# A change to a kernel

A Trainium2 kernel in Tile. Each change is traced through the code before it is run; then its result is given, and at the end why.

## The inputs

From the reference program:

~~~python
D_MODEL = 1024
BATCH = 1
SEQ = 256
DEPTH = 2
GRID_W = 64
CTX_LEN = 256
HEAD_DIM = 64
ATTN_WIDTH = D_MODEL // 2
N_Q_HEADS = ATTN_WIDTH // HEAD_DIM
N_KV_HEADS = N_Q_HEADS // 4
GQA_GROUP = N_Q_HEADS // N_KV_HEADS
KV_WIDTH = N_KV_HEADS * HEAD_DIM
POOL_WINDOWS = (2, 4, 8, 16)
N_POOL_GROUPS = len(POOL_WINDOWS)
POOL_WIDTH = D_MODEL // 4
POOL_GROUP = POOL_WIDTH // N_POOL_GROUPS
N_FOURIER_GROUPS = 4
FOURIER_WIDTH = D_MODEL // 4
FOURIER_GROUP = FOURIER_WIDTH // N_FOURIER_GROUPS
MIX_WIDTH = ATTN_WIDTH + POOL_WIDTH + FOURIER_WIDTH
Q_END = ATTN_WIDTH
K_END = Q_END + KV_WIDTH
KV_END = K_END + KV_WIDTH
POOL_END = KV_END + POOL_WIDTH
IN_WIDTH = POOL_END + FOURIER_WIDTH
D_FF = -(-8 * D_MODEL // (3 * 256)) * 256
Q_BLOCK = 128
ROPE_THETA = 10000.0
EPS = 1e-6
DEPTH_2 = 1
D_MIX = D_MODEL
D_ATT = D_MIX // 2
ATT_HEAD_DIM = 64
ATT_HEADS = D_ATT // ATT_HEAD_DIM
D_MLSTM = D_MIX - D_ATT
MLSTM_HEADS = 4
MLSTM_HEAD_DIM = D_MLSTM // MLSTM_HEADS
def setup_inputs(seed=0):
    out = dict(first_inputs(seed))
    for name, value in second_inputs(seed + 1).items():
        if name != "x":
            out[name + "_2"] = value
    return out
def setup_inputs(seed=0):
    import zlib
    import numpy as np
    out = dict(_drawn_inputs(seed))
    spreads = {}
    factors = {'b_ada': 2.732,
     'g_mix': 4.772,
     'g_ffn': 2.847,
     'q_gain': 8.0,
     'k_gain': 8.0,
     'pool_scale': 6.508,
     'b_ada_2': 3.596,
     'norm1_g_2': 8.0,
     'conv_b_2': 64.0,
     'attn_out_g_2': 8.0,
     'mlstm_out_g_2': 8.0,
     'norm2_g_2': 8.0,
     'b_rg_2': 8.0,
     'b_re_2': 34.337,
     'norm_f_g_2': 8.755}
    for name, (base, spread) in spreads.items():
        noise = np.random.default_rng([zlib.crc32(name.encode()), seed]).standard_normal(out[name].shape)
        drawn = base * np.exp(spread * noise) if base else spread * noise
        out[name] = jnp.asarray(drawn.astype(out[name].dtype))
    for name, factor in factors.items():
        out[name] = (out[name] * factor).astype(out[name].dtype)
    return out
~~~

## The kernel

This version passes the check below. Parts that the changes do not touch are left out, as marked.

~~~python
from contextlib import ExitStack
import concourse.bass as bass
import concourse.tile as tile
from concourse import mybir
from concourse.bass import ds
from concourse._compat import with_exitstack
F32 = mybir.dt.float32
F32R = mybir.dt.float32r
I32 = mybir.dt.int32
AF = mybir.ActivationFunctionType
OP = mybir.AluOpType
AX = mybir.AxisListType
PSUM = bass.MemoryType.PSUM
D = 1024
KD = 8
FF = 22
FBLK = ((0, 8), (8, 7), (15, 7))
EPS = 1e-6
DEPTH = 2
CAP = 32
TWO_PI = (6.28125, 0.0019350051879882812, 3.019916050561733e-07)
INV_2PI = 0.15915494309189535
HALF_PI = 1.5707963267948966
PI_IN = 3.1415925
MAGIC = 12582912.0
COLS = {}
_n = 0
for _name, _w in (
    [(f"b_ada{l}", 48) for l in range(DEPTH)]
    + [(f"g_mix{l}", 8) for l in range(DEPTH)]
    + [(f"g_ffn{l}", 8) for l in range(DEPTH)]
    + [(f"q_gain{l}", 1) for l in range(DEPTH)]
    + [(f"k_gain{l}", 1) for l in range(DEPTH)]
    + [(f"pool_scale{l}", 2) for l in range(DEPTH)]
    + [("b_ada2", 48), ("norm1_g", 8), ("norm2_g", 8), ("norm_f_g", 8), ("conv_w", 32), ("conv_b", 8),
       ("attn_g", 4), ("mlstm_g", 4), ("b_gate", 1), ("invf", 1), ("sign", 1)]
):
    COLS[_name] = (_n, _w)
    _n += _w
NCOLS = _n
@with_exitstack
def network(ctx: ExitStack, tc: tile.TileContext, a, out, dbg=None):
    nc = tc.nc
    PE, ACT, DVE, POOL = nc.tensor, nc.scalar, nc.vector, nc.gpsimd
    cst = ctx.enter_context(tc.tile_pool(name="cst", bufs=1))
    rawp = ctx.enter_context(tc.tile_pool(name="rawp", bufs=6))
    psum = ctx.enter_context(tc.tile_pool(name="psum", bufs=1, space=PSUM))
    def load(name, shape, dtype=F32):
        t = cst.tile(shape, dtype, name=name + "_sb", tag=name)
        nc.sync.dma_start(t, a[name])
        return t
    silu_c = load("cvec", [128, 2, KD, 32])
    cols = load("cols", [128, NCOLS])
    ident = load("ident", [128, 128])
    headsel = load("headsel", [128, 2])
    res = cst.tile([128, KD, 256], F32, name="res")
    def r_(k, s):
        return (res if s == 0 else resc)[:, k]
    onescol = cst.tile([128, 1], F32, name="onescol")
    POOL.memset(onescol, 1.0)
    acc2 = cst.tile([128, 256], F32, name="acc2")
    mhalf = cst.tile([128, 16], F32, name="mhalf")
    POOL.memset(mhalf, -0.5)
    def col(name, i=0, n=None):
        o, w = COLS[name]
        return cols[:, o + i:o + i + (n or 1)]
    def colv(name):
        o, w = COLS[name]
        return cols[:, o:o + w]
    raws, turn = [rawp] * 6, [0]
    def more_raw(name, n):
        p = ctx.enter_context(tc.tile_pool(name=name, bufs=n))
        t = turn[0] % len(raws)
        raws[:] = raws[t:] + raws[:t] + [p] * n
        turn[0] = 0
    def raw_load(src, n):
        pool = raws[turn[0] % len(raws)]
        turn[0] += 1
        t = pool.tile([128, 2048], F32, name="raw", tag="raw")
        nc.sync.dma_start(t[:, :n], src)
        return t
    def psmm():
        return psum.tile([128, 512], F32, name="mm", tag="mm", bufs=3)
    def pstp():
        return psum.tile([128, 512], F32, name="tp", tag="tp", bufs=2)
    ACT.activation(silu_c, silu_c, AF.Silu)
    mod = [cst.tile([128, 48, 2], F32, name=f"mod{i}") for i in range(3)]
    def ada(i, j, pool):
        ps = psum.tile([128, 512], F32, name="ada", tag="ada")
        cv = silu_c[:, 0 if i < 2 else 1]
        for u in range(2):
            w = raw_load(a["w_ada"][i, j, u], 2048)
            for g in range(4):
                PE.matmul(ps[32 * g:32 * g + 32, :], cv[:, 4 * u + g, :], w[:, 512 * g:512 * g + 512],
                          start=u == 0, stop=u == 1)
        r = pool.tile([128, 512], F32, name="adar", tag="adar", bufs=1)
        ACT.activation(r, ps, AF.Copy)
        pt = pstp()
        for q in range(4):
            PE.transpose(pt[:, 128 * q:128 * q + 128], r[:, 128 * q:128 * q + 128], ident)
        v = mod[i][:, 4 * j:4 * j + 4, :]
        DVE.reduce_sum(out=v, in_=pt.rearrange("p (q g c) -> p q c g", q=4, g=4)[:, :, 0:2, :], axis=AX.X)
        b = col(f"b_ada{i}", 4 * j, 4)
        DVE.tensor_tensor(out=v, in0=v, in1=b[:, :, None].to_broadcast([128, 4, 2]), op=OP.add)
    def ada_dve(i, j, pool):
        nv = 2 if i < 2 else 1
        accs = [pool.tile([128, 512], F32, name=f"dv{c}", tag=f"dv{c}", bufs=1) for c in range(nv)]
        for u in range(2):
            w = raw_load(a["w_ada"][i, j, u], 2048)
            for g in range(4):
                for c, ac in enumerate(accs):
                    sc, ws = silu_c[:, 0 if i < 2 else 1, 4 * u + g, c:c + 1], w[:, 512 * g:512 * g + 512]
                    if u + g == 0:
                        DVE.tensor_scalar(ac, ws, sc, None, op0=OP.mult)
                    else:
                        DVE.scalar_tensor_tensor(ac, ws, sc, ac, op0=OP.mult, op1=OP.add)
        for c, ac in enumerate(accs):
            pt = pstp()
            for q in range(4):
                PE.transpose(pt[:, 128 * q:128 * q + 128], ac[:, 128 * q:128 * q + 128], ident)
            v = mod[i][:, 4 * j:4 * j + 4, c]
            DVE.reduce_sum(out=v, in_=pt.rearrange("p (q t) -> p q t", q=4), axis=AX.X)
            DVE.tensor_tensor(out=v, in0=v, in1=col(f"b_ada{i}", 4 * j, 4), op=OP.add)
    def scale_half(t, i, sec, gname, h):
        s = slice(4 * h, 4 * h + 4)
        DVE.scalar_tensor_tensor(t[:, s], mod[i][:, 8 * sec + 4 * h:8 * sec + 4 * h + 4, :], 1.0,
                                 colv(gname)[:, s, None].to_broadcast([128, 4, 2]), op0=OP.add, op1=OP.mult)
    def scale_cols(i, sec, gname):
        t = cst.tile([128, KD, 2], F32, name=f"A{i}_{sec}")
        for h in range(2):
            scale_half(t, i, sec, gname, h)
        return t
    def split(p, raw, n):
        wh = p.wp.tile([128, 1024], F32R, name="wh", tag="wh")
        wl = p.wp.tile([128, 1024], F32R, name="wl", tag="wl")
        ACT.activation(wh[:, :n], raw, AF.Copy)
        p.count += 1
        eng = POOL if p.share and p.count % p.share == 0 else DVE
        eng.tensor_tensor(out=wl[:, :n], in0=raw, in1=wh[:, :n], op=OP.subtract)
        return wh, wl
    def linear(p, raw, kc, hh, hl, n, first=0):
        wh, wl = split(p, raw, kc * 128)
        ps = psmm()
        for kk in range(kc):
            k = (kk + first) % kc
            s = slice(128 * k, 128 * k + 128)
            for i, (w, h) in enumerate(((wh, hh), (wh, hl), (wl, hh))):
                PE.matmul(ps[:, :n], w[:, s], h[k][:, :n],
                          start=kk == 0 and i == 0, stop=kk == kc - 1 and i == 2)
        return ps
    def rstd_bc(p, acc, n):
        nt = n // 128
        pt = pstp()
        for c in range(nt):
            PE.matmul(pt[:, c:c + 1], acc[:, 128 * c:128 * c + 128], onescol, start=True, stop=True)
        ms = p.wk.tile([128, 4], F32, name="ms")
        DVE.tensor_scalar(ms[:, :nt], pt[:, :nt], 1.0 / D, EPS, op0=OP.mult, op1=OP.add)
        rs = p.wk.tile([128, 4], F32, name="rs")
        POOL.tensor_tensor(out=rs[:, :nt], in0=ms[:, :nt], in1=mhalf[:, :nt], op=OP.pow)
        bc = pstp()
        for c in range(nt):
            PE.transpose(bc[:, 128 * c:128 * c + 128], rs[:, c:c + 1].to_broadcast([128, 128]), ident)
        return bc
    def sq_acc(p, acc, k, parts):
        c = slice(256 * parts[0], 256 * parts[-1] + 256)
        sq = acc if k == 0 else p.wk.tile([128, p.n], F32, name="sq", tag="sq", bufs=2)
        for s in parts:
            ACT.activation(sq[:, 256 * s:256 * s + 256], r_(k, s), AF.Square)
        if k:
            DVE.tensor_tensor(out=acc[:, c], in0=acc[:, c], in1=sq[:, c], op=OP.add)
    def new_acc(p):
        return p.wk.tile([128, p.n], F32, name="acc", tag="acc", bufs=1)
    def htiles(p):
        return (p.hp.tile([128, p.n], F32R, name="hh", tag="hh"), p.hp.tile([128, p.n], F32R, name="hl", tag="hl"))
    def modulated(p, acc, n, A, i, sec, mid=None):
        bc = rstd_bc(p, acc, n)
        hh, hl = [], []
        for k in range(KD):
            if k == 4 and mid:
                mid()
            t = p.wk.tile([128, p.n], F32, name="t", tag="t")
            h1, h2 = htiles(p)
            for s in range(n // 256):
                c = slice(256 * s, 256 * s + 256)
                sh = mod[i][:, 8 * sec + k, s:s + 1]
                DVE.scalar_tensor_tensor(t[:, c], r_(k, s), A[:, k, s:s + 1], bc[:, c], op0=OP.mult, op1=OP.mult)
                ACT.activation(h1[:, c], t[:, c], AF.Identity, bias=sh)
                DVE.scalar_tensor_tensor(h2[:, c], t[:, c], sh, h1[:, c], op0=OP.add, op1=OP.subtract)
            hh.append(h1)
            hl.append(h2)
        return hh, hl
    def split_act(p, src, n, scale=None, dst=None):
        h1, h2 = dst or htiles(p)
        if scale is None:
            ACT.activation(h1[:, :n], src, AF.Copy)
            DVE.tensor_tensor(out=h2[:, :n], in0=src, in1=h1[:, :n], op=OP.subtract)
        else:
            ACT.activation(h1[:, :n], src, AF.Copy, scale=scale)
            DVE.scalar_tensor_tensor(h2[:, :n], src, scale, h1[:, :n], op0=OP.mult, op1=OP.subtract)
        return h1, h2
    todo = [(i, j) for i in range(3) for j in (0, 2, 1, *range(3, 12))]
    def fill(p, n, last=99, how=ada):
        for _ in range(n):
            if todo and todo[0] < (last, 0):
                how(*todo.pop(0), p.wk)
    class Pools:
        share = count = 0
    with ExitStack() as b1:
        hp = b1.enter_context(tc.tile_pool(name="hp", bufs=8))
        ap_ = b1.enter_context(tc.tile_pool(name="actp", bufs=20))
        wp = b1.enter_context(tc.tile_pool(name="wp", bufs=3))
        wk = b1.enter_context(tc.tile_pool(name="wk", bufs=2))
        c1 = b1.enter_context(tc.tile_pool(name="c1", bufs=1))
        resc = c1.tile([128, KD, 256], F32, name="resc")
        def load1(name, shape, src=None):
            t = c1.tile(shape, F32, name=name + "_sb", tag=name)
            nc.sync.dma_start(t, a[name] if src is None else src)
            return t
        P1 = Pools()
        P1.hp, P1.wp, P1.wk, P1.n = hp, wp, wk, 512
        nc.sync.dma_start(res, a["xT"])
        nc.sync.dma_start(resc, a["ctxT"])
        acc = new_acc(P1)
        for s in range(2):
            for k in range(KD):
                sq_acc(P1, acc, k, (s,))
        fill(P1, 2)
        A1 = cst.tile([128, KD, 2], F32, name="A0_1")
        scale_half(A1, 0, 1, "g_mix0", 0)
        first = []
        def second():
            first.append(raw_load(a["w_in"][0, 0], 2048))
            fill(P1, 2)
            scale_half(A1, 0, 1, "g_mix0", 1)
        hh, hl = modulated(P1, acc, 512, A1, 0, 0, second)
        for l in range(DEPTH):
            n = 512 if l == 0 else 256
            ns = n // 256
            if l:
                hh, hl = modulated(P1, acc, 512, scale_cols(l, 1, f"g_mix{l}"), l, 0)
                fill(P1, 2)
            if dbg is not None and f"h{l}" in dbg:
                for k in range(KD):
                    nc.sync.dma_start(dbg[f"h{l}"][:, k], hh[k].bitcast(F32))
            def project(u):
                raw = first.pop() if first else raw_load(a["w_in"][l, u], 2048)
                for e in range(2):
                    i = 2 * u + e
                    m = 512 if i in (0, 1) else n
                    yield i, m, linear(P1, raw[:, 1024 * e:1024 * e + 1024], KD, hh, hl, m)
            def head_norm(ps, m, gain):
                t = ap_.tile([128, 512], F32, name="qt", tag="a")
                sq = wk.tile([128, 512], F32, name="sq")
                ACT.activation(t[:, :m], ps[:, :m], AF.Copy)
                ACT.activation(sq[:, :m], ps[:, :m], AF.Square)
                mc = m // 128
                pt = pstp()
                for c in range(mc):
                    PE.matmul(pt[:, 2 * c:2 * c + 2], sq[:, 128 * c:128 * c + 128], headsel, start=True, stop=True)
                st = wk.tile([128, 2, 8], F32, name="st")
                DVE.tensor_scalar(st[:, 0, :2 * mc], pt[:, :2 * mc], EPS, None, op0=OP.add)
                POOL.tensor_tensor(out=st[:, 1, :2 * mc], in0=st[:, 0, :2 * mc], in1=mhalf[:, :2 * mc], op=OP.pow)
                return t, st, m, gain
            def head_norm2(t, st, m, gain):
                mc = m // 128
                stw = wk.tile([128, 4, 128], F32, name="stw", tag="sq")
                DVE.tensor_copy(stw[:, :mc].rearrange("p a (b c) -> p a b c", b=2),
                                st[:, 1, :2 * mc].rearrange("p (a b) -> p a b", b=2)[:, :, :, None]
                                .to_broadcast([128, mc, 2, 64]))
                bc = pstp()
                for c in range(mc):
                    PE.transpose(bc[:, 128 * c:128 * c + 128], stw[:, c], ident)
                DVE.scalar_tensor_tensor(t[:, :m], t[:, :m], gain, bc[:, :m], op0=OP.mult, op1=OP.mult)
                sw = wk.tile([128, 256], F32, name="sw")
                DVE.stream_shuffle(sw, t[:, :256], [(x + 16) % 32 for x in range(32)])
                DVE.tensor_tensor(out=sw, in0=sw, in1=ropec[:, 1], op=OP.mult)
                DVE.tensor_tensor(out=t[:, :256], in0=t[:, :256], in1=ropec[:, 0], op=OP.mult)
                DVE.tensor_tensor(out=t[:, :256], in0=t[:, :256], in1=sw, op=OP.add)
                return t
            qT, pend = [], []
            for u in range(3):
                for i, m, ps in project(u):
                    if i == 1 and l == 0:
                        ropec = load1("ropec", [128, 2, 256])
                        dftc = load1("dftc", [128, 256])
                        dftt = load1("dftt", [128, 4, 256])
                        icnt = load1("icnt", [128, 2, 256])
                        upad = c1.tile([128, 2, 2, 272], F32, name="upad")
                        POOL.memset(upad, 0.0)
                    if pend:
                        qT.append(head_norm2(*pend.pop()))
                    if i == 1:
                        vT = ap_.tile([128, 512], F32, name="vT", tag="a")
                        ACT.activation(vT, ps, AF.Copy)
                        pt = pstp()
                        for c in range(4):
                            PE.transpose(pt[:, 128 * c:128 * c + 128], vT[:, 128 * c:128 * c + 128], ident)
                        vtok = ap_.tile([128, 512], F32, name="vtok", tag="a")
                        DVE.tensor_copy(vtok, pt)
                    else:
                        pend.append(head_norm(ps, m, col(f"q_gain{l}" if i else f"k_gain{l}")))
            wpool = load1("wpool", [128, 2, 128], a["wpool"][l])
            wfour = load1("wfour", [128, 2, 128], a["wfour"][l])
            for i, m, ps in project(3):
                if pend:
                    qT.append(head_norm2(*pend.pop()))
                for s in range(ns):
                    ACT.activation(upad[:, i - 6, s, 8:264], ps[:, 256 * s:256 * s + 256], AF.Copy)
            kT = qT.pop(0)
            mh, ml = [None] * KD, [None] * KD
            for i in range(4):
                po = psmm()
                for s in range(ns):
                    nk = 512 if s == 0 else 256
                    k0 = 0 if s == 0 else 256
                    PT = {}
                    for b in range(2):
                        r = slice(64 * b, 64 * b + 64)
                        pT = [ap_.tile([128, 2, 256], F32, name="pT", tag="a") for _ in range(nk // 256)]
                        for t in range(2):
                            sc = psum.tile([128, 512], F32, name="sc", tag="sc", bufs=2)
                            q0 = 256 * s + 128 * t
                            PE.matmul(sc[:, :nk], qT[i][r, q0:q0 + 128], kT[r, k0:k0 + nk], start=True, stop=True)
                            mx = wk.tile([128, 4], F32, name="mx", bufs=4)
                            DVE.reduce_max(out=mx[:, 0:1], in_=sc[:, :nk], axis=AX.X)
                            DVE.tensor_scalar(mx[:, 1:2], mx[:, 0:1], -0.125, None, op0=OP.mult)
                            p = wk.tile([128, 512], F32, name="p")
                            ACT.activation(p[:, :nk], sc[:, :nk], AF.Exp, bias=mx[:, 1:2], scale=0.125,
                                           accum_out=mx[:, 2:3])
                            DVE.reciprocal(mx[:, 3:4], mx[:, 2:3])
                            DVE.tensor_scalar(p[:, :nk], p[:, :nk], mx[:, 3:4], None, op0=OP.mult)
                            pt = pstp()
                            for c in range(nk // 128):
                                PE.transpose(pt[:, 128 * c:128 * c + 128], p[:, 128 * c:128 * c + 128], ident)
                            for c in range(nk // 256):
                                ACT.activation(pT[c][:, :, 128 * t:128 * t + 128],
                                               pt[:, 256 * c:256 * c + 256].rearrange("p (c q) -> p c q", q=128),
                                               AF.Copy)
                        PT[b] = pT
                    for c in range(nk // 128):
                        for b in range(2):
                            vc = k0 // 128 + c
                            PE.matmul(po[64 * b:64 * b + 64, 256 * s:256 * s + 256],
                                      vtok[:, 128 * vc + 64 * b:128 * vc + 64 * b + 64], PT[b][c // 2][:, c % 2, :],
                                      start=c == 0, stop=c == nk // 128 - 1)
                dst = [ap_.tile([128, 512], F32R, name="ma", tag="a") for _ in range(2)]
                mh[i], ml[i] = split_act(P1, po[:, :n], n, dst=dst)
                fill(P1, 2 - l)
            uf = []
            for i, m, ps in project(4):
                t = ap_.tile([128, 512], F32, name="uf", tag="a")
                ACT.activation(t[:, :n], ps[:, :n], AF.Copy)
                uf.append(t)
            for z in range(2):
                d = wk.tile([128, 2, 256], F32, name="pd", tag="t")
                s2 = wk.tile([128, 2, 272], F32, name="s2", tag="p")
                s4 = wk.tile([128, 2, 272], F32, name="s4", tag="p")
                U = upad[:, z]
                DVE.tensor_tensor(out=s2[:, :ns, 1:272], in0=U[:, :ns, 0:271], in1=U[:, :ns, 1:272], op=OP.add)
                DVE.tensor_tensor(out=s4[:, :ns, 2:271], in0=s2[:, :ns, 1:270], in1=s2[:, :ns, 3:272], op=OP.add)
                lo, hi = s2, s4
                if z == 1:
                    DVE.tensor_tensor(out=s2[:, :ns, 4:269], in0=s4[:, :ns, 2:267], in1=s4[:, :ns, 6:271], op=OP.add)
                    DVE.tensor_tensor(out=s4[:, :ns, 8:265], in0=s2[:, :ns, 4:261], in1=s2[:, :ns, 12:269], op=OP.add)
                for r, src in ((slice(0, 64), lo), (slice(64, 128), hi)):
                    DVE.tensor_tensor(out=d[r, :ns], in0=src[r, :ns, 8:264],
                                      in1=icnt[r, z, None, :].to_broadcast([64, ns, 256]), op=OP.mult)
                DVE.tensor_tensor(out=d[:, :ns], in0=d[:, :ns], in1=U[:, :ns, 8:264], op=OP.subtract)
                ps = psmm()
                PE.matmul(ps[:, :n], wpool[:, z], d.rearrange("p a b -> p (a b)")[:, :n], start=True, stop=True)
                mh[4 + z], ml[4 + z] = split_act(P1, ps[:, :n], n, col(f"pool_scale{l}", z))
            for z in range(2):
                ab = [ap_.tile([128, 2, 256], F32, name="ab", tag="a") for _ in range(ns)]
                for s in range(ns):
                    pa = psmm()
                    for c in range(2):
                        o = 256 * s + 128 * c
                        PE.matmul(pa[:, 256 * c:256 * c + 256], uf[z][:, o:o + 128], dftc, start=True, stop=True)
                    DVE.tensor_copy(ab[s], pa.rearrange("p (c x) -> p c x", c=2))
                pf = psmm()
                for s in range(ns):
                    for c in range(2):
                        for w in range(2):
                            PE.matmul(pf[:, 256 * s:256 * s + 256], ab[s][:, c, 128 * w:128 * w + 128],
                                      dftt[:, 2 * w + c], start=c == 0 and w == 0, stop=c == 1 and w == 1)
                ft = wk.tile([128, 512], F32, name="t")
                ACT.activation(ft[:, :n], pf[:, :n], AF.Copy)
                ps = psmm()
                PE.matmul(ps[:, :n], wfour[:, z], ft[:, :n], start=True, stop=True)
                mh[6 + z], ml[6 + z] = split_act(P1, ps[:, :n], n)
            if dbg is not None and f"m{l}" in dbg:
                for k in range(KD):
                    nc.sync.dma_start(dbg[f"m{l}"][:, k, :n], mh[k][:, :n].bitcast(F32))
            acc = new_acc(P1)
            for u in range(4):
                raw = raw_load(a["w_out"][l, u], 2048)
                for e in range(2):
                    k = 2 * u + e
                    ps = linear(P1, raw[:, 1024 * e:1024 * e + 1024], KD, mh, ml, n, first=4)
                    for s in range(ns):
                        c = slice(256 * s, 256 * s + 256)
                        DVE.scalar_tensor_tensor(r_(k, s), ps[:, c], mod[l][:, 16 + k, s:s + 1], r_(k, s),
                                                 op0=OP.mult, op1=OP.add)
                    sq_acc(P1, acc, k, range(ns))
            A2 = scale_cols(l, 4, f"g_ffn{l}")
            fh, fl = modulated(P1, acc, n, A2, l, 3)
            fill(P1, 2)
            acc = new_acc(P1)
            for bi, (f0, fn) in enumerate(FBLK):
                ah, al = [], []
                for f in range(f0, f0 + fn):
                    raw = raw_load(a["w_gu"][l, f], 2048)
                    pg = linear(P1, raw[:, 0:1024], KD, fh, fl, n)
                    sg = wk.tile([128, 512], F32, name="sg", tag="t")
                    ACT.activation(sg[:, :n], pg[:, :n], AF.Silu)
                    pu = linear(P1, raw[:, 1024:2048], KD, fh, fl, n)
                    DVE.tensor_tensor(out=sg[:, :n], in0=sg[:, :n], in1=pu[:, :n], op=OP.mult)
                    h1 = ap_.tile([128, 512], F32R, name="ah", tag="a")
                    h2 = ap_.tile([128, 512], F32R, name="al", tag="a")
                    ACT.activation(h1[:, :n], sg[:, :n], AF.Copy)
                    DVE.tensor_tensor(out=h2[:, :n], in0=sg[:, :n], in1=h1[:, :n], op=OP.subtract)
                    ah.append(h1)
                    al.append(h2)
                    if l == 0 and f % 2:
                        fill(P1, 1, 2, ada_dve)
                for u in range(4):
                    w = fn * 128
                    raw = raw_load(a[f"w_dn{bi}"][l, u], 2 * w)
                    for e in range(2):
                        k = 2 * u + e
                        ps = linear(P1, raw[:, w * e:w * e + w], fn, ah, al, n)
                        for s in range(ns):
                            c = slice(256 * s, 256 * s + 256)
                            DVE.scalar_tensor_tensor(r_(k, s), ps[:, c], mod[l][:, 40 + k, s:s + 1], r_(k, s),
                                                     op0=OP.mult, op1=OP.add)
                        if bi == len(FBLK) - 1 and l == 0:
                            sq_acc(P1, acc, k, (0, 1))
    A1 = scale_cols(2, 1, "norm1_g")
    more_raw("rawp2", 3)
    with ExitStack() as b2:
        P2 = Pools()
        P2.hp = b2.enter_context(tc.tile_pool(name="hp2", bufs=12))
        P2.wp = b2.enter_context(tc.tile_pool(name="wp2", bufs=2))
        P2.wk = wk = b2.enter_context(tc.tile_pool(name="wk2", bufs=2))
        P2.n, P2.share = 256, 3
        c2 = b2.enter_context(tc.tile_pool(name="c2", bufs=1))
        def load2(name, shape, src=None):
            t = c2.tile(shape, F32, name=name + "_sb", tag=name)
            nc.sync.dma_start(t, a[name] if src is None else src)
            return t
        acc = new_acc(P2)
        for k in range(KD):
            sq_acc(P2, acc, k, (0,))
        posi = c2.tile([128, 256], I32, name="posi")
        nc.sync.dma_start(posi, bass.AP(tensor=a["pos"].tensor, offset=a["pos"].offset, ap=[[0, 128], [1, 256]]))
        ang = c2.tile([128, 256], F32, name="ang")
        DVE.tensor_copy(ang, posi)
        DVE.tensor_scalar(ang, ang, colv("invf"), None, op0=OP.mult)
        rope2 = c2.tile([128, 2, 256], F32, name="rope2")
        for i, (shift, quarter) in enumerate(((0.25, HALF_PI), (0.0, 0.0))):
            kf = wk.tile([128, 256], F32, name="kf", tag="t")
            r = rope2[:, i]
            DVE.tensor_scalar(kf, ang, INV_2PI, shift, op0=OP.mult, op1=OP.add)
            DVE.tensor_scalar(kf, kf, MAGIC, MAGIC, op0=OP.add, op1=OP.subtract)
            DVE.scalar_tensor_tensor(r, kf, -TWO_PI[0], ang, op0=OP.mult, op1=OP.add)
            for c in TWO_PI[1:]:
                DVE.scalar_tensor_tensor(r, kf, -c, r, op0=OP.mult, op1=OP.add)
            if quarter:
                DVE.tensor_scalar(r, r, quarter, None, op0=OP.add)
            DVE.tensor_scalar(r, r, PI_IN, -PI_IN, op0=OP.min, op1=OP.max)
            ACT.activation(r, r, AF.Sin)
        DVE.tensor_scalar(rope2[:, 1], rope2[:, 1], colv("sign"), None, op0=OP.mult)
        cmask = load2("cmask", [128, 384])
        tmask = load2("tmask", [128, 128])
        wgate = load2("wgate", [128, 512])
        sel4 = c2.tile([4, 4, 128], F32, name="sel4")
        nc.sync.dma_start(sel4, a["sel4"])
        ones4 = c2.tile([4, 256], F32, name="ones4")
        POOL.memset(ones4, 1.0)
        hh, hl = modulated(P2, acc, 256, A1, 2, 0)
        fill(P2, 2)
        gw = split(P2, wgate, 512)
        pg = psmm()
        for k in range(KD):
            s = slice(64 * k, 64 * k + 64)
            for i, (w, h) in enumerate(((0, hh), (0, hl), (1, hh))):
                PE.matmul(pg[0:64, 0:256], gw[w][:, s], h[k], start=k == 0 and i == 0, stop=k == KD - 1 and i == 2)
        R = c2.tile([4, 5, 256], F32, name="rows")
        ig, fr, af, lf, cum = (R[:, i] for i in range(5))
        bb, Mt, mt = ig, fr, af
        bg = colv("b_gate")
        ACT.activation(ig, pg[0:4, 0:256], AF.Identity, bias=bg[0:4])
        ACT.activation(fr, pg[32:36, 0:256], AF.Identity, bias=bg[32:36])
        ACT.activation(af, fr, AF.Abs)
        ACT.activation(af, af, AF.Exp, scale=-1.0)
        ACT.activation(af, af, AF.Ln, bias=1.0)
        DVE.scalar_tensor_tensor(lf, fr, 0.0, af, op0=OP.min, op1=OP.subtract)
        c0, c1_ = slice(0, 128), slice(128, 256)
        for c in (c0, c1_):
            DVE.tensor_tensor_scan(cum[:, c], ones4[:, c], lf[:, c], 0.0, op0=OP.mult, op1=OP.add)
        DVE.tensor_tensor(out=bb, in0=ig, in1=cum, op=OP.subtract)
        DVE.tensor_tensor_scan(Mt[:, c0], ones4[:, c0], bb[:, c0], 0.0, op0=OP.mult, op1=OP.max)
        m1 = c2.tile([4, 1], F32, name="m1")
        DVE.tensor_tensor(out=m1, in0=Mt[:, 127:128], in1=cum[:, 127:128], op=OP.add)
        DVE.tensor_tensor_scan(Mt[:, c1_], ones4[:, c1_], bb[:, c1_], m1, op0=OP.mult, op1=OP.max)
        DVE.tensor_tensor(out=mt, in0=cum, in1=Mt, op=OP.add)
        b0p = lf[:, c0]
        DVE.tensor_scalar(b0p, bb[:, c0], cum[:, 127:128], None, op0=OP.add)
        pc = pstp()
        for i, src in enumerate((bb[:, c0], bb[:, c1_], b0p, mt[:, c0], mt[:, c1_])):
            PE.transpose(pc[:, 4 * i:4 * i + 4], src, ident[0:4, 0:4])
        mc = c2.tile([128, 5, 4], F32, name="mcols")
        DVE.tensor_copy(mc, pc[:, 0:20].rearrange("p (a b) -> p a b", b=4))
        def pair(u):
            raw = raw_load(a["w_in2"][u], 2048)
            for e in range(2):
                yield 2 * u + e, linear(P2, raw[:, 1024 * e:1024 * e + 1024], KD, hh, hl, 256)
        def tokmajor(name, dst):
            ps = [psmm(), psmm()]
            for u in range(2):
                raw = raw_load(a[name][u], 2048)
                for e in range(2):
                    wh, wl = split(P2, raw[:, 1024 * e:1024 * e + 1024], 1024)
                    for kk in range(2):
                        k = 4 * u + 2 * e + kk
                        s = slice(512 * kk, 512 * kk + 512)
                        for t in range(2):
                            tt = slice(128 * t, 128 * t + 128)
                            for i, (h, w) in enumerate(((hh, wh), (hl, wh), (hh, wl))):
                                PE.matmul(ps[t], h[k][:, tt], w[:, s], start=k == 0 and i == 0,
                                          stop=k == KD - 1 and i == 2)
            for t in range(2):
                ACT.activation(dst[:, t], ps[t], AF.Copy)
        qk_a = c2.tile([128, 8, 256], F32, name="qk_a")
        for u in range(4, 8):
            for i, ps in pair(u):
                t = qk_a[:, i - 8]
                ACT.activation(t, ps[:, 0:256], AF.Copy)
                sw = wk.tile([128, 256], F32, name="sw")
# ... lines 540 to 543 left out
        v_a = c2.tile([128, 2, 512], F32, name="v_a")
        tokmajor("w_va", v_a)
        yh, yl = [None] * KD, [None] * KD
        araw = c2.tile([128, 4, 256], F32, name="araw")
        rsum = c2.tile([128, 2, 8], F32, name="rsum")
        s16 = c2.tile([128, 16], F32, name="s16")
        for i in range(4):
            po = psmm()
            PT = []
            for b in range(2):
                r = slice(64 * b, 64 * b + 64)
                sc = psum.tile([128, 512], F32, name="sc", tag="sc", bufs=2)
                PE.matmul(sc[:, 0:128], qk_a[r, i, 0:128], qk_a[r, 4 + i, 0:128], start=True, stop=True)
                PE.matmul(sc[:, 128:384], qk_a[r, i, 128:256], qk_a[r, 4 + i, 0:256], start=True, stop=True)
                p = wk.tile([128, 384], F32, name="p")
                DVE.tensor_tensor(out=p, in0=sc[:, 0:384], in1=cmask, op=OP.add)
                mx = wk.tile([128, 2], F32, name="mx", bufs=4)
# ... lines 561 to 569 left out
                pT = wk.tile([128, 384], F32, name=f"pT{b}")
# ... lines 571 to 579 left out
            sq = wk.tile([128, 256], F32, name="sq2", tag="sq")
# ... lines 581 to 590 left out
        DVE.tensor_scalar(s16, s16, EPS, None, op0=OP.add)
        POOL.tensor_tensor(out=s16, in0=s16, in1=mhalf, op=OP.pow)
        DVE.tensor_tensor(out=rs, in0=rs, in1=s16, op=OP.mult)
        for i in range(4):
            stw = wk.tile([128, 2, 128], F32, name="stw", tag="sq")
# ... lines 596 to 603 left out
        qk_m = c2.tile([128, 8, 256], F32, name="qk_m")
        for u in range(4):
            for i, ps in pair(u):
                up = wk.tile([128, 260], F32, name="up", tag="sq")
                POOL.memset(up[:, 0:4], 0.0)
                ACT.activation(up[:, 4:260], ps[:, 0:256], AF.Copy)
                cw = lambda j: col("conv_w", 8 * j + i)
                t = wk.tile([128, 256], F32, name="cv", tag="t")
# ... lines 612 to 615 left out
        v_m = c2.tile([128, 2, 512], F32, name="v_m")
        tokmajor("w_vm", v_m)
        o_m = c2.tile([128, 4, 256], F32, name="o_m")
# ... lines 619 to 622 left out
        nraw = c2.tile([128, 4, 256], F32, name="nraw")
        st2 = c2.tile([128, 2, 2, 4], F32, name="st2")
        for h in range(4):
            pb = pstp()
            PE.matmul(pb[:, 0:256], sel4[:, h], Mt, start=True, stop=True)
            dm = wk.tile([128, 384], F32, name="dm", tag="p")
# ... lines 629 to 632 left out
            ps = psum.tile([128, 512], F32, name="sc", tag="sc", bufs=2)
            PE.matmul(ps[:, 0:256], qk_m[:, 4 + h, c0], qk_m[:, h], start=True, stop=True)
            PE.matmul(ps[:, 256:384], qk_m[:, 4 + h, c1_], qk_m[:, h, c1_], start=True, stop=True)
            sd = wk.tile([128, 384], F32, name="sd")
# ... lines 637 to 646 left out
            if h % 2:
                fill(P2, 1)
            ACT.activation(nraw[:, h], pn[:, 0:256], AF.Copy)
            sq = wk.tile([128, 256], F32, name="sq2", tag="sq")
# ... lines 651 to 654 left out
        s8 = c2.tile([128, 4, 8], F32, name="s8")
# ... lines 656 to 662 left out
        DVE.tensor_scalar(t8, t8, 1.0 / 128, EPS, op0=OP.mult, op1=OP.add)
        POOL.tensor_tensor(out=t8, in0=t8, in1=mhalf[:, 0:8], op=OP.pow)
        DVE.tensor_tensor(out=r8, in0=r8, in1=t8, op=OP.mult)
        for h in range(4):
# ... lines 667 to 672 left out
            yh[4 + h], yl[4 + h] = split_act(P2, hm, 256)
        if dbg is not None and "y2" in dbg:
            nc.sync.dma_start(dbg["y2"][:, 0:4], araw)
            nc.sync.dma_start(dbg["y2"][:, 4:8], nraw)
        for u in range(4):
            raw = raw_load(a["w_out2"][u], 2048)
            for e in range(2):
                k = 2 * u + e
                ps = linear(P2, raw[:, 1024 * e:1024 * e + 1024], KD, yh, yl, 256)
                DVE.scalar_tensor_tensor(res[:, k], ps[:, 0:256], mod[2][:, 16 + k, 0:1], res[:, k],
                                         op0=OP.mult, op1=OP.add)
                sq_acc(P2, acc2, k, (0,))
    late = ctx.enter_context(tc.tile_pool(name="late", bufs=1))
    XG = late.tile([128, KD, 1024], F32, name="XG")
    h2T = late.tile([128, KD, 256], F32, name="h2T")
    rk = late.tile([128, 2, 32], F32, name="rk")
    wt = late.tile([128, 2, 4, 8], F32, name="wt")
    cnt = late.tile([128, 33], I32, name="cnt")
    iota = late.tile([128, 40], F32, name="iota")
# ... lines 692 to 694 left out
    P3.wk = wk = ctx.enter_context(tc.tile_pool(name="wk3", bufs=1))
    P3.n = 256
    br = ExitStack()
    c3 = br.enter_context(tc.tile_pool(name="c3", bufs=1))
    if True:
        def load3(name, shape):
            t = c3.tile(shape, F32, name=name + "_sb", tag=name)
            nc.sync.dma_start(t, a[name])
            return t
# ... lines 704 to 709 left out
        for k in range(KD):
            t = wk.tile([128, 256], F32, name="t", tag="sq", bufs=2)
            DVE.scalar_tensor_tensor(t, res[:, k], A2[:, k, 0:1], bc[:, 0:256], op0=OP.mult, op1=OP.mult)
            ACT.activation(h2T[:, k], t, AF.Identity, bias=mod[2][:, 24 + k, 0:1])
        pl = pstp()
        for t in range(2):
# ... lines 716 to 718 left out
        lg = c3.tile([128, 2, 36], F32, name="lg")
        DVE.tensor_tensor(out=lg, in0=pl[:, 0:72].rearrange("p (a b) -> p a b", b=36),
                          in1=rbias[:, None, :].to_broadcast([128, 2, 36]), op=OP.add)
        hk = c3.tile([128, 2, 1024], F32R, name="hk")
        hr = c3.tile([128, 2, 1024], F32R, name="hr")
        for t in range(2):
            for q in range(2):
                pt = psum.tile([128, 512], F32, name="sc", tag="sc", bufs=2)
# ... lines 727 to 731 left out
        def small(name, *shape):
            return c3.tile([128, *shape], F32, name=name)
        def first_max(x, n, name):
            m = small(name + "m", 2)
            DVE.reduce_max(out=m, in_=x, axis=AX.X)
            o = small(name, 2, n)
            DVE.tensor_tensor(out=o, in0=x, in1=m[:, :, None].to_broadcast([128, 2, n]), op=OP.is_equal)
            DVE.tensor_tensor(out=o, in0=o, in1=iota[:, None, 32:32 + n].to_broadcast([128, 2, n]), op=OP.mult)
            km = small(name + "k", 2)
            DVE.reduce_max(out=km, in_=o, axis=AX.X)
            DVE.tensor_tensor(out=o, in0=o, in1=km[:, :, None].to_broadcast([128, 2, n]), op=OP.is_equal)
            return o, m
# ... lines 744 to 751 left out
        E = small("E", 2, 4, 8)
# ... lines 753 to 767 left out
        def outer(o, e):
            DVE.tensor_tensor(out=o, in0=goh[:, :, :, None].to_broadcast([128, 2, 4, 8]),
                              in1=e[:, :, None, :].to_broadcast([128, 2, 4, 8]), op=OP.mult)
# ... lines 771 to 788 left out
        def slots(t, e0, n, o):
            DVE.tensor_tensor(out=o.rearrange("p (e s) -> p e s", s=32),
                              in0=rk[:, t, e0:e0 + n, None].to_broadcast([128, n, 32]),
                              in1=iota[:, None, 0:32].to_broadcast([128, n, 32]), op=OP.is_equal)
        def gather(q):
            OH = c3.tile([128, 2, 512], F32R, name="OH")
# ... lines 795 to 807 left out
        def scatter_matrix(q):
            o = wk.tile([128, 2, 128], F32, name="ohw", tag="sq", bufs=2)
# ... lines 810 to 817 left out
            WT = wk.tile([128, 256], F32, name="WT")
            DVE.tensor_copy(WT, pt[:, 0:256])
            return WT
        gather(0)
        if dbg is not None and "h2" in dbg:
            nc.sync.dma_start(dbg["h2"], h2T)
    def overflow():
        with ExitStack() as bo:
            ov = bo.enter_context(tc.tile_pool(name="ov", bufs=1))
            dr = bo.enter_context(tc.tile_pool(name="ovd", bufs=1, space=bass.MemoryType.DRAM))
            wo = ov.tile([128, 2, 32], F32, name="wo")
# ... lines 829 to 832 left out
            wrow = ov.tile([32, 256], F32, name="wrow")
            DVE.tensor_copy(wrow, pt[0:32, 0:256])
            wd = dr.tile([8, 4, 256], F32, name="wd")
            nc.sync.dma_start(wd.rearrange("q e t -> (q e) t"), wrow)
            w13 = ov.tile([128, KD, 2, 128], F32, name="w13")
            w2 = ov.tile([128, 4, 256], F32, name="w2")
            wb = ov.tile([128, 256], F32, name="wb")
            act = ov.tile([128, 4, 256], F32, name="act")
            with tc.For_i(0, 8) as q:
                for e in range(4):
                    p, j = divmod(e, 2)
                    n = nc.values_load(cnt[0:1, ds(q * 4 + e, 1)], min_val=0, max_val=256)
                    with tc.If(n > CAP):
# ... lines 846 to 858 left out
                        for k in range(KD):
# ... lines 860 to 866 left out
                            for f in range(4):
                                PE.matmul(ps[:, 0:256], w2[:, f, o:o + 128], act[:, f], start=f == 0, stop=f == 3)
                            DVE.scalar_tensor_tensor(res[:, k], ps[:, 0:256], mod[2][:, 40 + k, 0:1],
                                                     res[:, k], op0=OP.mult, op1=OP.add)
    if True:
        most = nc.values_load(cnt[0:1, 32:33], min_val=0, max_val=256)
        acc = new_acc(P3)
        for q in range(8):
# ... lines 875 to 884 left out
            WT = scatter_matrix(q)
            g = wk.tile([128, 512], F32, name="g")
# ... lines 887 to 891 left out
            aT = wk.tile([128, 512], F32, name="aT")
            DVE.tensor_copy(aT, pt)
            py = [psum.tile([128, 512], F32, name="sc", tag="sc", bufs=2) for _ in range(2)]
            y = wk.tile([128, 2, 512], F32, name="y", tag="y", bufs=2)
            for m in range(2):
# ... lines 897 to 910 left out
                for c in range(2):
# ... lines 912 to 915 left out
                    for e in range(2):
                        k = 4 * m + 2 * c + e
                        DVE.scalar_tensor_tensor(res[:, k], po[:, 256 * e:256 * e + 256], mod[2][:, 40 + k, 0:1],
                                                 res[:, k], op0=OP.mult, op1=OP.add)
                        if q == 7:
# ... lines 921 to 928 left out
        for c in range(2):
            o = wk.tile([128, 4, 256], F32, name="o", tag="y", bufs=2)
# ... lines 931 to 935 left out
def layout(inp):
    import numpy as np
    f = lambda n: np.asarray(inp[n])
    A = {}
# ... lines 940 to 949 left out
    def ntiles(w, per=2):
        k, n = w.shape
        w = w.reshape(k // 128, 128, n // (128 * per), per, 128)
        return w.transpose(2, 1, 3, 0, 4).reshape(n // (128 * per), 128, -1)
# ... lines 954 to 963 left out
    def put(name, v):
        o, w = COLS[name]
        cols[:, o:o + w] = v
    for l in range(DEPTH):
# ... lines 968 to 970 left out
        put(f"q_gain{l}", np.tile(f("q_gain")[l], 2)[:, None])
        put(f"k_gain{l}", np.tile(f("k_gain")[l], 2)[:, None])
# ... lines 973 to 1008 left out
    def blockdiag(w):
        o = np.zeros((DEPTH, 128, 2, 128), np.float32)
        for g in range(4):
            r = 64 * (g % 2)
            o[:, r:r + 64, g // 2, r:r + 64] = w[:, g]
        return o
# ... lines 1015 to 1051 left out
def kernel(**inputs):
# ... lines 1053 to 1057 left out
    args = {k[:-3]: nc.dram_tensor(k, v.shape, mybir.dt.from_np(v.dtype), kind="ExternalInput").ap()
            for k, v in arrays.items()}
    out = nc.dram_tensor("out", (128, KD, 256), F32, kind="ExternalOutput").ap()
# ... lines 1061 to 1065 left out
~~~

## The check

Each version is built for the chip and then run in the instruction-level simulator with its race detector on. The run must end, and the outputs must be finite and agree with the reference within bounds. A version can fail by a data race, a semaphore race, a deadlock, NaN or inf, wrong values, a read of memory that it has not written, or a refusal by the build. The simulator fills memory that was never written with NaN and refuses most reads of bytes that still belong to an earlier tile. Tile gives a tile its slot at its first write; tiles of one tag take their slots in the order in which the code first writes them, while other ready work may be reordered; a deadlock over slots is found when the kernel is built.

## Change 1, to the kernel above

~~~diff
--- before.py
+++ after.py
@@ -17,6 +17,7 @@
 FBLK = ((0, 8), (8, 7), (15, 7))
 EPS = 1e-6
 DEPTH = 2
+FILL1 = (3, 7, 11, 13, 17, 19)
 CAP = 32
 TWO_PI = (6.28125, 0.0019350051879882812, 3.019916050561733e-07)
 INV_2PI = 0.15915494309189535
@@ -345,7 +346,7 @@
                                       start=c == 0, stop=c == nk // 128 - 1)
                 dst = [ap_.tile([128, 512], F32R, name="ma", tag="a") for _ in range(2)]
                 mh[i], ml[i] = split_act(P1, po[:, :n], n, dst=dst)
-                fill(P1, 2 - l)
+                fill(P1, 1 + i % 2, 1)
             uf = []
             for i, m, ps in project(4):
                 t = ap_.tile([128, 512], F32, name="uf", tag="a")
@@ -421,8 +422,10 @@
                     DVE.tensor_tensor(out=h2[:, :n], in0=sg[:, :n], in1=h1[:, :n], op=OP.subtract)
                     ah.append(h1)
                     al.append(h2)
-                    if l == 0 and f % 2:
-                        fill(P1, 1, 2, ada_dve)
+                    if f % 2 and (l == 0 or f in FILL1):
+                        fill(P1, 1, l + 2, ada_dve)
+                if l == 0 and bi == 0:
+                    fill(P1, 1, 2, ada_dve)
                 for u in range(4):
                     w = fn * 128
                     raw = raw_load(a[f"w_dn{bi}"][l, u], 2 * w)
~~~

### Trace

1. The hunks, in order.
 - Hunk 1 adds the Python tuple `FILL1 = (3, 7, 11, 13, 17, 19)`. It touches no memory.
 - Hunk 2 makes the attention fill `fill(P1, 1 + i % 2, 1)`. It alters when `(i, j)` items run and caps them at `(1, 0)`. Touched: tag `ada` PSUM, `adar`, `tp`, `raw`, `mod`.
 - Hunk 3 lets `ada_dve` run in both layers with cap `l + 2`, and adds one `ada_dve` after block 0 of layer 0. Touched: tags `dv0`, `dv1`, `raw`, `tp`, and `mod`, now including `mod[2]`.

2. Layer 0 up to the FFN. `todo` per i is j = 0, 2, 1, 3, 4..11. The prologue takes (0,0),(0,2), then `second()` takes (0,1),(0,3). Attention trips take 1, 2, 1, 2, which is six items: (0,4)..(0,9). Is the gate ready for `w_out`? It reads columns 16..23, which are j 4 and 5: yes. `scale_cols(0, 4, ..)` reads columns 32..39, j 8 and 9: the last attention trip wrote them. `modulated(.., 0, 3)` reads 24..31, j 6 and 7: written. The uncapped `fill(P1, 2)` then takes (0,10),(0,11), ahead of the reads of `mod[0][:, 40 + k]`.

3. Layer 0 FFN. Odd f in block 0: 1, 3, 5, 7, four items, plus the new one after it, five. Block 1: 9, 11, 13, three. Block 2: 15, 17, 19, 21, four. The sum is 12, exactly (1,0)..(1,11). With i = 1, `nv` is 2, so both columns of every `mod[1]` group are written. Layer 1's `scale_cols(1, 1, ..)` and the 512-wide `modulated` find both columns.

4. Does the extra call after block 0 strain slots? `ah`/`al` hold 16 of 20 slots of tag `a`, which `ada_dve` does not use. Its `dv0`/`dv1` have one slot each, last read by the previous call's transposes. Those need only `tp` banks, which the `reduce_sum` frees. The `raw` tile is released after its eight multiplies. No cycle forms, and no tag or byte count is new, so a space sum is not needed.

5. Layer 1. `fill(P1, 2)` takes (2,0),(2,2) with `ada`. In attention `todo[0]` is (2,1), and `(2,1) < (1,0)` is false, so nothing runs. The fill after the FFN's `modulated` takes (2,1),(2,3) with `ada`. The FFN condition `f % 2 and f in FILL1` holds at 3, 7, 11, 13, 17, 19 with cap 3: six `ada_dve` calls for (2,4)..(2,9). In P2, `fill(P2, 2)` takes (2,10),(2,11); the `h % 2` fills find an empty list. Every group of `mod[2]` has a call before its consumers.

6. Do those calls write all that is read? In `ada`, `v = mod[i][:, 4 * j:4 * j + 4, :]` covers columns c = 0 and 1. In `ada_dve`, `nv = 2 if i < 2 else 1` gives one accumulator, and `v = mod[i][:, 4 * j:4 * j + 4, c]` writes c = 0 only. Thus `mod[2][:, 16:40, 1]` gets no writer. `mod` is a `cst` tile of its own name with no memset.

7. The readers of columns 16..39. The `w_out2` gate uses `mod[2][:, 16 + k, 0:1]`, and `h2T` uses the bias `mod[2][:, 24 + k, 0:1]`: c = 0 only, sound. For scale section 4, columns 32..39, the P3 code reads `A2[:, k, 0:1]`. Its assignment lies in left-out lines 704 to 709. The visible helper is `scale_cols`, whose `scale_half` reads `mod[i][:, 8 * sec + 4 * h:8 * sec + 4 * h + 4, :]`, all of both columns. A scale for `norm2_g` built that way reads `mod[2][:, 32:40, 1]`, which (2,8) and (2,9) left unwritten. Previously `ada` wrote them.

8. Could `scale_cols(2, 1, "norm1_g")` meet this too? It reads columns 8..15, j 2 and 3, both by `ada`: complete. So the first exposure is `A2` of the third part. Its c = 1 result is unused, so the values of the output would be right, yet the read itself is of memory never written.

9. Operands of `ada_dve` at i = 2: the scalar `silu_c[:, 1, 4u+g, 0:1]` is a `[128, 1]` fp32 SBUF operand, legal for the Vector engine, and `DVE.reduce_sum` takes a single PSUM input. Nothing is wrong there.

10. Weighing. Order, slots, and c = 0 data hold. The one fault is the unwritten second column of `mod[2]` for the section 4 scale, met on every schedule if `A2` is made by `scale_cols`, as its name and shape indicate. The forecast is a read of never-written memory; the same bytes could be reported as NaN on the way.

Verdict before the run: it reads memory that it has not written, or goes out of bounds (chance of passing: 13 in 100).

### Result

The version read memory that it had not written, or went out of bounds.

~~~text
RuntimeError: Attempt to read data for sbuf tensor mod2_81 (id: 16) accessed memory that's partially uninitialized
~~~

## Trying a fix

Steps 6 and 7 already found this. The message's `mod2_81` (id 16) is the tile `mod[2]`; `ada_dve` leaves column 1 of groups j = 4..9 unwritten. The reader, likely a `scale_cols` in left-out lines, needs defined bytes in column 1, which one `memset` beside the allocation supplies for every reader.

~~~diff
--- before.py
+++ after.py
@@ -87,4 +87,5 @@
     ACT.activation(silu_c, silu_c, AF.Silu)
     mod = [cst.tile([128, 48, 2], F32, name=f"mod{i}") for i in range(3)]
+    POOL.memset(mod[2], 0.0)
     def ada(i, j, pool):
         ps = psum.tile([128, 512], F32, name="ada", tag="ada")
~~~

The `memset` precedes every other write of `mod[2]`, so `ada` and `ada_dve` overwrite what they own and column 1 of the six groups stays 0. A section 4 scale then gives a finite, unused second column. Tile orders the Pool write before the Vector writes, and no tile or byte is added. What remains is a fault in left-out P3 lines or one hidden so far; steps 2 to 5 account for all 36 groups, so that risk is small. Chance of passing: 91 in 100.

The patched version passed the check.

The pass confirms that defining column 1 of `mod[2]` is enough for the check; the patched version was not run on a chip. The `memset` gives zeros, not the values that `ada` computed there, and no printed line carries either to the output, so it only quiets the check. It keeps the whole change. The reader stays a guess at left-out lines. Taking `nv` as 2 in `ada_dve` would also write the column, with more Vector work.

## Why change 1 failed

The deciding rule, that a read must find written bytes, is the check's. Before the change the caps sent every `mod[2]` item through `ada`, whose slice takes both columns, and that protected the read. The printed consumers of columns 16 to 39, and the printed read of `A2`, take `0:1`, so no printed result needs column 1. If the reader is the section 4 scale, stale values on a chip would land only in its unused column, and only the checker would object (not run).

The trace in hindsight. The cause was reached by the true route. Step 6 decided it, by comparing the slice written in `ada` with the one in `ada_dve` at i = 2. Its range 16 to 39 recounts as j = 4 to 9, and the item counts of steps 2, 3 and 5 hold.

Steps 7 and 8 rested on left-out lines: that `A2` comes from `scale_cols` is inferred from `A2[:, k, 0:1]` and the only printed helper. The message confirms the tensor, not the reader. It also settles that the unwritten-read check stops the run, the doubt left in step 10 about a NaN report. The trace named no second fault, and the patched version showed none.

To carry over. When work is moved from one helper to another that fills the same tile, compare the exact slices both write for each index value newly sent there, and check them against readers that take the whole slice even where a column's result is unused.
